# A change to a kernel

A Trainium2 kernel in Tile. Each change is traced through the code before it is run; then its result is given, and at the end why.

## The inputs

From the reference program:

~~~python
D_MODEL = 1024
BATCH = 1
SEQ = 256
DEPTH = 2
N_MIXERS = 2
N_ATTN_LAYERS = (DEPTH + 1) // 2
N_SSM_LAYERS = DEPTH // 2
D_FF = 2816
ATTN_HEADS = 16
ATTN_HEAD_DIM = 64
KV_RANK = 256
IDX_HEADS = 8
IDX_HEAD_DIM = 64
TOPK_MAX = 256
Q_BLOCK = 128
ATTN_Q_DIM = ATTN_HEADS * ATTN_HEAD_DIM
ATTN_IN = ATTN_Q_DIM + KV_RANK + IDX_HEADS * IDX_HEAD_DIM + IDX_HEAD_DIM + IDX_HEADS
SSM_INNER = 2 * D_MODEL
SSM_HEAD_DIM = 64
SSM_HEADS = SSM_INNER // SSM_HEAD_DIM
SSM_GROUPS = 4
SSM_STATE = 128
SSM_CONV = 4
SSM_CHUNK = 128
SSM_CONV_DIM = SSM_INNER + 2 * SSM_GROUPS * SSM_STATE
SSM_IN = SSM_INNER + SSM_CONV_DIM + SSM_HEADS
DEEPNORM_ALPHA = (2.0 * DEPTH) ** 0.25
DEEPNORM_BETA = (8.0 * DEPTH) ** -0.25
LN_EPS = 1e-5
RMS_EPS = 1e-6
kernel_name = 'hybrid_dsa_ssd_macaron_deepnorm'
~~~

The reference program's inputs, by name, type and shape:

~~~text
x: float32 [1, 256, 1024]
ln_g: float32 [2, 3, 1024]
ln_b: float32 [2, 3, 1024]
ffn1_w_in: float32 [2, 1024, 5632]
ffn1_w_out: float32 [2, 2816, 1024]
ffn2_w_in: float32 [2, 1024, 5632]
ffn2_w_out: float32 [2, 2816, 1024]
attn_w_in: float32 [1, 1024, 1864]
attn_kv_norm: float32 [1, 256]
attn_w_uk: float32 [1, 16, 64, 256]
attn_w_uv: float32 [1, 16, 256, 64]
attn_w_out: float32 [1, 1024, 1024]
ssm_w_in: float32 [1, 1024, 5152]
ssm_conv_w: float32 [1, 4, 3072]
ssm_conv_b: float32 [1, 3072]
ssm_dt_bias: float32 [1, 32]
ssm_a_log: float32 [1, 32]
ssm_d: float32 [1, 32]
ssm_norm_g: float32 [1, 2048]
ssm_w_out: float32 [1, 2048, 1024]
~~~

## The kernel

This version passes the check below. Parts that the changes do not touch are left out, as marked.

~~~python
from contextlib import ExitStack
import numpy as np
import concourse.bass as bass
import concourse.tile as tile
from concourse import mybir
from concourse._compat import with_exitstack
from concourse.masks import make_identity
F32 = mybir.dt.float32
F32R = mybir.dt.float32r
AF = mybir.ActivationFunctionType
ALU = mybir.AluOpType
AX = mybir.AxisListType
D = 1024
SEQ = 256
DEPTH = 2
DK = D // 128
FF = 2816
NJ = FF // 128
HEADS = 16
HD = 64
KVR = 256
IH = 8
TOPK = 64
INNER = 2048
SH = 32
SG = 4
ALPHA = (2.0 * DEPTH) ** 0.25
LN_EPS = 1e-5
RMS_EPS = 1e-6
MASKED = -1e30
TAKEN = -3e38
OQ, OC, OQI, OKI, OWI = 0, 1024, 1280, 1792, 1856
OZ, OXS, OB, OCC, ODT = 0, 2048, 4096, 4608, 5120
NA_ATTN = KVR + IH + HD
class Plan:
    def __init__(self):
        self.raws, self.forms = [], []
    def raw(self, a):
        self.raws.append(a)
        return len(self.raws) - 1
    def append(self, a):
        self.forms.append((self.raw(a), None, False))
        return self.forms[-1][0]
    def sum(self, r, other, dma=False):
        self.forms.append((r, other, dma))
WIDE = 2
MOST = 2500
def ffn_plan():
    s = [(6, [[0], [1], [2], [3]]), (10, [[4], [5], [8], [9]]), (14, [[6], [7], [12], [13]]),
         (18, [[10], [11], [16], [17]])]
    return [('R', 4, []), ('R', 5, [])] + [('S', *a) for a in s], [14, 15, 20, 21, 18, 19]
def ffn_units(ws, wi, wo, wide):
    def colblk(c0):
        return wi[:, c0:c0 + 128]
    def ktile(blk):
        n = blk.shape[1]
        return blk.reshape(DK, 128, n).transpose(1, 0, 2)
    def out_unit(j):
        ws.append(wo[j * 128:(j + 1) * 128])
# ... lines 60 to 65 left out
    def quarter(j, kh):
        blk = np.concatenate([wi[:, j * 128:(j + 2) * 128], wi[:, FF + j * 128:FF + (j + 2) * 128]], axis=1)
        t = ktile(blk)
        return [t[:, k:k + 2].reshape(128, -1) for k in (4 * kh, 4 * kh + 2)]
    steps, last = ffn_plan()
    for kind, j, outs in steps:
        if kind == 'S':
            outs = list(outs)
            def out():
                for o in outs.pop(0):
                    out_unit(o)
# ... lines 77 to 85 left out
            for i in range(2):
                ws.sum(b12[i], b22[i], True)
            b21 = [ws.append(a) for a in quarter(j, 1)]
            out()
            for i in range(2):
                ws.sum(b11[i], b21[i], True)
            out()
        else:
            ws.append(ktile(colblk(j * 128)).reshape(128, -1))
            ws.append(ktile(colblk(FF + j * 128)).reshape(128, -1))
            for o in outs:
                out_unit(o)
    for j in last:
        out_unit(j)
def a_units(ws, blk, per):
    t = blk.reshape(DK, 128, -1).transpose(1, 0, 2)
    for k in range(0, DK, per):
        n = min(per, DK - k)
        ws.append(t[:, k:k + n].reshape(128, -1))
def b_units(ws, wi, c0, n):
    for c in range(c0, c0 + n * 128, 128):
        ws.append(wi[:, c:c + 128].reshape(DK, 128, 128).transpose(1, 0, 2).reshape(128, -1))
def attn_units(ws, wi, uk, uv, wo):
    blk = np.concatenate([wi[:, OC:OC + KVR], wi[:, OWI:OWI + IH], wi[:, OKI:OKI + HD]], axis=1)
# ... lines 110 to 114 left out
    for w in (ukt, uvt):
        for r in range(2):
            ws.append(w[r * 128:(r + 1) * 128])
    b_units(ws, wi, OQ + 512, 4)
    for k in range(8):
        ws.append(wo[k * 128:(k + 1) * 128])
def ssd_units(ws, wi, wo):
    def zcol(g):
        return wi[:, OZ + g * 512:OZ + (g + 1) * 512]
    def out(g, k0, k1):
        for k in range(4 * g + k0, 4 * g + k1):
            ws.append(wo[k * 128:(k + 1) * 128])
    def xs(g, i0, i1):
        b_units(ws, wi, OXS + g * 512 + i0 * 128, i1 - i0)
# ... lines 129 to 142 left out
WARM = 3
FILL = 2
def all_units(v):
    ws = Plan()
    ffn_units(ws, v['ffn1_w_in'][0], v['ffn1_w_out'][0], WIDE)
    attn_units(ws, v['attn_w_in'][0], v['attn_w_uk'][0], v['attn_w_uv'][0], v['attn_w_out'][0])
    ffn_units(ws, v['ffn2_w_in'][0], v['ffn2_w_out'][0], WIDE)
    ffn_units(ws, v['ffn1_w_in'][1], v['ffn1_w_out'][1], WIDE)
    ssd_units(ws, v['ssm_w_in'][0], v['ssm_w_out'][0])
    ffn_units(ws, v['ffn2_w_in'][1], v['ffn2_w_out'][1], WIDE)
    return ws
class Weights:
    def __init__(self, nc, raw_tile, split_pool, src, widths, forms, slots, raws):
        self.nc, self.raw_tile, self.sp, self.src = nc, raw_tile, split_pool, src
        self.widths, self.forms, self.slots, self.raws = widths, forms, slots, raws
# ... lines 158 to 168 left out
        for u, f in enumerate(forms):
            self.prior[u] = last.get(f[0], (-1, None))
            last[f[0]] = (u, u)
            if f[1] is not None:
                last[f[1]] = (last.get(f[1], (-1, None))[0], u)
            for r in f[:2]:
                if r is not None:
                    self.uses[r] = self.uses.get(r, 0) + 1
    def parts(self, u):
        w = self.widths[self.forms[u][0]]
        return [(0, w // 2), (w // 2, w // 2)] if u == 0 else [(0, w)]
    def load(self):
        r = self.loaded
        w = self.widths[r]
        t = self.raw_tile("raw")
        for c, n in self.parts(0) if r == 0 else [(0, w)]:
            self.nc.sync.dma_start(t[:, c:c + n], bass.AP(tensor=self.src.tensor, offset=self.offs[r] + c,
                                                          ap=[[w, 128], [1, n]]))
        self.raw[r] = t
        self.loaded += 1
    def used(self, r):
        self.uses[r] -= 1
        if not self.uses[r]:
            self.raw.pop(r)
            self.dead += 1
    def owe(self, cols):
        self.debt += cols
    def product(self):
        self.debt = max(self.debt - 2400, 0)
    def add(self, u):
        r, other, _ = self.forms[u]
        self.nc.gpsimd.dma_start(self.raw[r], self.raw[other], accum_op=ALU.add)
        self.used(other)
        self.added.add(u)
        self.adds.remove(u)
    def early(self):
        for u in self.adds[:8]:
            r, other, _ = self.forms[u]
            form, use = self.prior[u]
            if max(r, other) < self.loaded and max(form, -1) < self.made and form not in self.late \
                    and (use is None or use < self.summed):
                self.add(u)
    def sum(self):
        u = self.summed
        r, other, dma = self.forms[u]
        while self.loaded <= max(r, other or 0):
            self.load()
        if other is not None and u not in self.added:
            held = [i for i, v in enumerate(self.late) if self.forms[v][0] == r]
            if held:
                self.lows(len(self.late) - 1 - held[-1])
            if dma:
                self.add(u)
            else:
                self.nc.vector.tensor_add(self.raw[r], self.raw[r], self.raw[other])
                self.owe(self.widths[r])
                self.used(other)
        self.summed += 1
    def sums(self, ahead=2):
        self.early()
        while self.summed < min(self.n, self.made + ahead):
            u = self.summed
            form = self.prior[u][0]
            if self.forms[u][1] is not None and u not in self.added and (form >= self.made or form in self.late):
                return
            self.sum()
        self.early()
    def make(self, between=None):
# ... lines 237 to 242 left out
        h = self.sp.tile([128, 1024], F32R, name=f"wh{u}", tag="wh", bufs=self.slots)
        lo = self.sp.tile([128, 1024], F32R, name=f"wl{u}", tag="wl", bufs=self.slots)
        for c, n in self.parts(u):
            if u in self.scale:
                nc.scalar.activation(h[:, c:c + n], raw[:, c:c + n], AF.Copy, scale=self.scale[u])
            else:
                nc.scalar.copy(h[:, c:c + n], raw[:, c:c + n])
            if between:
                nc.vector.tensor_sub(lo[:, c:c + n], raw[:, c:c + n], h[:, c:c + n].bitcast(F32))
                if not c:
                    between()
        if u in self.by_dma:
# ... lines 255 to 258 left out
        else:
            self.late.append(u)
        self.hl[u] = (h, lo)
        self.made += 1
        self.owe(w)
    def lows(self, keep=0):
        while len(self.late) > max(keep, 0):
            u = self.late.pop(0)
            h, lo = self.hl[u]
            r = self.forms[u][0]
# ... lines 269 to 278 left out
    def prefetch(self):
        while self.loaded < self.nraw and self.loaded < self.dead + self.raws:
            self.load()
    def highs(self, n=1):
        while n and self.made < self.n and self.made < self.done + self.slots:
            self.make()
            n -= 1
    def pump(self, n=1, now=False, most=None, plain=False):
        now = now or not self.defer
        if not now:
            self.lows()
        while n and self.made < self.n and self.made < self.done + self.slots:
            if most is not None and self.debt > most and self.made > self.done + 5:
                break
            if plain and self.forms[self.made][1] is not None and self.summed <= self.made:
                break
            self.make()
# ... lines 296 to 300 left out
    def get(self, u):
        while self.made <= u:
            assert self.made < self.done + self.slots, (u, self.done)
            self.make()
        if u in self.late:
            self.lows(len(self.late) - 1 - self.late.index(u))
        return self.hl[u]
    def retire(self, upto):
        for u in [u for u in self.hl if u < upto]:
            self.free(u)
    def free(self, u):
        self.hl.pop(u)
        self.done += 1
def head_banks(n, per, base=0):
    return [[base + b + p + 2 * i for i in range(per)] for b in range(0, n, 2 * per) for p in range(2)]
def bcast_rows(ap, off, n):
    return bass.AP(tensor=ap.tensor, offset=ap.offset + off, ap=[[0, 128], [1, n]])
@with_exitstack
def trunk_kernel(ctx: ExitStack, tc: tile.TileContext, widths, forms, x, ln_g, ln_b, wts, kvg, convp,
                 dt_bias, a_log, d_skip, norm_g, out):
    nc = tc.nc
    SLOTS, RAWS = 10, 4
    consts = ctx.enter_context(tc.tile_pool(name="consts", bufs=1))
    ring = ctx.enter_context(tc.tile_pool(name="ring", bufs=1))
    wk = ctx.enter_context(tc.tile_pool(name="wk", bufs=1))
    dram = ctx.enter_context(tc.tile_pool(name="dram", bufs=1, space=bass.MemoryType.DRAM))
    psum = ctx.enter_context(tc.tile_pool(name="psum", bufs=1, space=bass.MemoryType.PSUM))
    ctx.enter_context(tc.manual_schedule())
    cnt = [0]
    def nm(s):
        cnt[0] += 1
        return f"{s}_{cnt[0]}"
    def f4(s):
        return wk.tile([128, 1024], F32, name=nm(s), tag="f4", bufs=12)
    def f2(s):
        return wk.tile([128, 512], F32, name=nm(s), tag="f2", bufs=9)
    def f1(s):
        return wk.tile([128, 256], F32, name=nm(s), tag="f1", bufs=6)
    def r2(s):
        return wk.tile([128, 512], F32R, name=nm(s), tag="r2", bufs=10)
    def tiny(s, n=32):
        return wk.tile([128, n], F32, name=nm(s), tag=f"tiny{n}", bufs=14 if n == 32 else 4)
    def consts_w(s):
        return wk.tile([128, 64], F32, name=nm(s), tag="sp" + s, bufs=1)
    def pmm():
        return psum.tile([128, 512], F32, name=nm("pmm"), tag="pmm", bufs=2)
    spare = [0]
    def pspare(n):
        spare[0] = (spare[0] + 1) % (n + 2)
        if spare[0] < 2:
            return pmm()
        a, b = divmod(spare[0] - 2, 2)
        return psum.tile([128, 512], F32, name=nm("psp"), tag=f"acc{a}{b}", bufs=1)
    def ptr():
        return psum.tile([128, 512], F32, name=nm("ptr"), tag="ptr", bufs=2)
    W = Weights(nc, f4, ring, wts, widths, forms, SLOTS, RAWS)
    xs_ = [consts.tile([128, D], F32, name=f"x{t}") for t in range(2)]
    def load_x(eng, t, hf):
        c = slice(hf * 512, (hf + 1) * 512)
        eng.dma_start(xs_[t][:, c], x[0, t * 128:(t + 1) * 128, c])
    for t in range(2):
        load_x(nc.scalar, t, 0)
    for _ in range(2):
        W.load()
    for t in range(2):
        load_x(nc.sync, t, 1)
    for _ in range(2):
        W.load()
    half = consts.tile([128, 1], F32, name="half")
    nc.vector.memset(half, 0.5)
    nc.scalar.activation(half, half, AF.Silu)
    ident = consts.tile([128, 128], F32, name="ident")
    make_identity(nc, ident)
    warm = ptr()
    def warm_up(n):
        for i in range(n):
            nc.tensor.transpose(warm[:, (i % 4) * 128:(i % 4 + 1) * 128], ident, ident)
    warm_up(10)
    tri = consts.tile([128, 128], F32, name="tri")
# ... lines 380 to 382 left out
    after = consts.tile([128, 128], F32, name="after")
    nc.gpsimd.memset(after, 1.0)
    nc.gpsimd.affine_select(after, after, pattern=[[-1, 128]], compare_op=ALU.is_gt, fill=0.0,
                            base=0, channel_multiplier=1)
    cbias = consts.tile([128, 128], F32, name="cbias")
# ... lines 388 to 390 left out
    mhalf = consts.tile([128, 1], F32, name="mhalf")
    nc.gpsimd.memset(mhalf, -0.5)
    kvg_sb = consts.tile([128, 2], F32, name="kvg_sb")
    convp_sb = consts.tile([128, 5, 24], F32, name="convp_sb")
    dtb = consts.tile([128, SH], F32, name="dtb")
    al = consts.tile([128, SH], F32, name="al")
    ng_sb = consts.tile([128, 16], F32, name="ng_sb")
    dsk = consts.tile([128, SH], F32, name="dsk")
    def load_consts():
        for t, a in ((kvg_sb, kvg), (convp_sb, convp), (dtb, bcast_rows(dt_bias, 0, SH)),
                     (al, bcast_rows(a_log, 0, SH)), (ng_sb, norm_g), (dsk, bcast_rows(d_skip, 0, SH))):
            nc.sync.dma_start(t, a)
    def rsqrt_pool(src, eps, scale=1.0):
        n = src.shape[1]
        e = tiny("rse")
        nc.gpsimd.tensor_scalar(e[:, :n], src, float(scale), float(eps), op0=ALU.mult, op1=ALU.add)
        o = tiny("rs")
        nc.gpsimd.tensor_tensor(o[:, :n], e[:, :n], mhalf.to_broadcast([128, n]) if n > 1 else mhalf, op=ALU.pow)
        return o[:, :n]
    def split_psum(H, L, ps):
        nc.scalar.copy(H, ps)
        nc.vector.tensor_sub(L, ps, H.bitcast(F32))
    def mm3(ps, lh, ll, rh, rl, first, last, on=False):
        nc.tensor.matmul(ps, lh, rh, start=first, stop=False, skip_group_check=on)
        nc.tensor.matmul(ps, lh, rl, start=False, stop=False, skip_group_check=on)
        nc.tensor.matmul(ps, ll, rh, start=False, stop=last, skip_group_check=on)
    class XT:
        def __init__(self, ff=False):
            self.ff, self.ps, self.forms = ff, {}, {}
            self.HL = wk.tile([128, DK, 2 * SEQ], F32R, name=nm("xT"), tag="xT", bufs=1)
            self.H, self.L = self.HL[:, :, :SEQ], self.HL[:, :, SEQ:]
        def fill(self, t, hfs=(0, 1)):
            for hf in hfs:
                if self.ff:
                    ps = self.ps[t, hf] = psum.tile([128, 512], F32, name=nm("pxT"), tag=f"acc{t}{hf}", bufs=1)
                else:
                    ps = ptr()
                for i in range(4):
                    k = 4 * hf + i
                    nc.tensor.transpose(ps[:, i * 128:(i + 1) * 128], xs_[t][:, k * 128:(k + 1) * 128], ident)
                sl = (slice(None), slice(4 * hf, 4 * hf + 4), slice(t * 128, (t + 1) * 128))
                split_psum(self.H[sl], self.L[sl], ps.rearrange("p (k t) -> p k t", k=4))
        def sums(self, i):
            if not i:
                self.tmp = f4("xq")
            a, b = self.tmp[:, :512], self.tmp[:, 512:]
            def high(name, o):
                self.forms[name] = [wk.tile([128, 512], F32R, name=nm("xf"), tag="f2", bufs=9) for _ in range(2)]
                nc.scalar.copy(self.forms[name][0], o)
            def low(name, o):
                nc.vector.tensor_sub(self.forms[name][1], o, self.forms[name][0].bitcast(F32))
            if i == 0:
                nc.scalar.copy(b, self.ps[1, 0])
            elif i == 1:
                nc.vector.tensor_sub(a, b, self.ps[1, 1])
# ... lines 446 to 462 left out
        def side(self, name):
            if name in self.forms:
                H, L = self.forms[name]
                return lambda k: (H[:, k * 128:(k + 1) * 128], L[:, k * 128:(k + 1) * 128])
            t, c = int(name[1]) - 1, int(name[2]) - 1
            sl = slice(t * 128, (t + 1) * 128)
            return lambda k: (self.H[:, 4 * c + k, sl], self.L[:, 4 * c + k, sl])
    def load_ln(i):
        g, b = f4("lng"), f4("lnb")
        nc.sync.dma_start(g, bcast_rows(ln_g, i * D, D))
        nc.sync.dma_start(b, bcast_rows(ln_b, i * D, D))
        return g, b
    def layernorm(t, acc, c, gb, store=False, rest=None, mid=None, pre=None):
        g, b = gb
        st = tiny("st")
        x_ = xs_[t]
        def add(c0, c1, a):
            nc.vector.scalar_tensor_tensor(x_[:, c0:c1], a, c / ALPHA, x_[:, c0:c1], op0=ALU.mult, op1=ALU.add)
        w = D // 2 if rest is None else D // 4
        n = D // w
        for i in range(n):
            if i * w % 512 == 0:
                add(i * w, i * w + 512, acc[i * w // 512])
            if rest is not None and i == n - 1:
                add(i * w, D, rest)
            if pre and i == n - 1:
# ... lines 489 to 496 left out
        def center(sl):
            nc.vector.scalar_tensor_tensor(x_[:, sl], x_[:, sl], mv[:, 0:1], g[:, sl],
                                           op0=ALU.subtract, op1=ALU.mult)
        def scale(sl):
            nc.vector.scalar_tensor_tensor(x_[:, sl], x_[:, sl], rstd, b[:, sl], op0=ALU.mult, op1=ALU.add)
            if store:
                nc.sync.dma_start(out[0, t * 128:(t + 1) * 128, sl], x_[:, sl])
# ... lines 504 to 512 left out
    def accs(only=None):
        return {t: [psum.tile([128, 512], F32, name=nm("acc"), tag=f"acc{t}{h}", bufs=1) for h in range(2)]
                for t in range(2) if only in (None, t)}
    def proj_a(ps, xT, t, u0, n, per, retire, k0=0, k1=DK):
        for k in range(k0, k1):
            H, L = W.get(u0 + k // per)
            c = (k % per) * n
            sl = slice(t * 128, (t + 1) * 128)
            mm3(ps, xT.H[:, k, sl], xT.L[:, k, sl], H[:, c:c + n], L[:, c:c + n], k == 0, k == DK - 1)
            if retire and (k % per == per - 1 or k == DK - 1):
                W.retire(u0 + k // per + 1)
    def proj_b(ps, xT, u, retire=True):
        H, L = W.get(u)
        for k in range(DK):
            c = slice(k * 128, (k + 1) * 128)
            mm3(ps, H[:, c], L[:, c], xT.H[:, k, :], xT.L[:, k, :], k == 0, k == DK - 1)
        if retire:
            W.retire(u + 1)
    def proj_w(ps, xT, u):
        H, L = W.get(u)
        for k in range(DK):
            nc.tensor.matmul(ps, H[:, k * 128:(k + 1) * 128], xT.HL[:, k, :], start=k == 0, stop=False)
        for k in range(DK):
            nc.tensor.matmul(ps[:, :SEQ], L[:, k * 128:(k + 1) * 128], xT.H[:, k, :], start=False, stop=k == DK - 1)
        W.retire(u + 1)
    def out_k(acc, t, lh, ll, u, first, last):
        H, L = W.get(u)
        for hf in range(2):
            c = slice(hf * 512, (hf + 1) * 512)
            mm3(acc[t][hf], lh, ll, H[:, c], L[:, c], first, last)
    def tail(acc, c, gb, ks, u, lhs, first, last, hook=None, early=0, ff=False, own=False):
# ... lines 544 to 550 left out
        for t in range(2):
            for s, (i, hf) in enumerate(order[t]):
                if s == n and not t and hook:
                    hook()
                if s == n + FILL and t and not last:
                    nxt = XT(ff)
                    nxt.fill(0)
                    if own:
                        W.lows(1)
                H, L = W.get(u + i)
# ... lines 561 to 564 left out
                if t and hf:
                    W.free(u + i)
                    if s < 2 * n - 2:
                        W.highs()
                        if s < n + FILL - early and not own:
                            W.lows()
            rest = None
            if t and last:
                rest = pmm()[:, :256]
                for q, ps in enumerate((acc[t][1][:, :256], rest)):
                    ws = slice(512 + q * 256, 768 + q * 256)
                    for i, k in enumerate(ks):
                        H, L = W.get(u + i)
                        mm3(ps, *lhs(k, t), H[:, ws], L[:, ws], q == 1 and i == 0, i == n - 1)
            if t:
                W.lows(len(W.late) - 2)
            layernorm(t, acc[t], c, gb, last, rest, (lambda: W.lows(len(W.late) - 1)) if t and not last else None)
            if not t:
                W.highs(8)
                W.lows()
        return nxt
    def ffn(xT, u0, ln_i, first=False, last=False, ff=False):
        W.raws = 7
        W.defer = False
        W.debt = 0
        u = u0
        hH, hL = {}, {}
        for w in range(WIDE):
            hH[w], hL[w] = r2("hH"), r2("hL")
        queue = []
        def later(f, d=1):
            while len(queue) < d:
                queue.append([])
            queue[d - 1].append(f)
        def items():
            for f in queue.pop(0) if queue else []:
                f()
        def step(n=2, most=MOST, plain=False):
            items()
            W.pump(n, most=most, plain=plain)
        ready = {}
        def turn(w, hs):
            pt = psum.tile([128, 512], F32, name=nm("pht"), tag=f"acc1{w}", bufs=1) if w < WIDE else ptr()
            v = pt.rearrange("p (j t) -> p j t", j=2)
            for t in range(2):
                for i in range(2):
                    nc.tensor.transpose(v[:, i, t * 128:(t + 1) * 128], hs[t][:, i * 128:(i + 1) * 128], ident)
            nc.scalar.copy(hH[w], pt)
            return lambda: nc.vector.tensor_sub(hL[w], pt, hH[w].bitcast(F32))
        def glu(t, w, c, sil=None):
            g, h = (c[:, :256], c[:, 256:]) if sil is None else (sil, f1("h"))
            nc.scalar.activation(g, c[:, :256], AF.Silu)
            out_of = sil is not None and (w >= WIDE or (t and w and not first))
            if out_of:
                nc.scalar.copy(h, c[:, 256:])
            def mul():
                nc.vector.tensor_mul(h, h if out_of else c[:, 256:], g)
                W.owe(800)
                ready.setdefault(w, {})[t] = h
                if len(ready[w]) == 2:
                    later(lambda: later(turn(w, ready.pop(w))), 2)
            later(mul)
        def wide(t, w, ps, k0, k1):
            proj_a(ps, xT, t, u + 4 * w, 512, 2, t == 1, k0, k1)
        if first:
            W.make(between=lambda: xT.fill(0, [0]))
            warm_up(WARM)
            xT.fill(1, [0])
            for w in range(WIDE):
                ps = [ptr(), ptr()] if w else [pmm(), pmm()]
                for k in range(0, DK, 2):
                    for t in range(2):
                        if (w, k, t) == (0, 0, 1):
                            W.pump(1, now=True)
                        if (w, k) == (0, 2):
                            xT.fill(t, [1])
                            W.pump(1 + 2 * t, now=True)
                        if (w, k, t) == (0, 4, 1):
                            W.pump(3, now=True)
                        wide(t, w, ps[t], k, k + 2)
                    if w:
                        items()
                        W.pump(1, now=True)
                for t in range(2):
                    glu(t, w, ps[t], f1("sil"))
                if not w:
                    for i in range(8):
                        later(lambda i=i: xT.sums(i), 1 + i)
        else:
            for t in range(2):
                for w in range(WIDE):
                    ps = pmm()
                    if t:
                        for k in range(0, DK, 2):
                            wide(t, w, ps, k, k + 2)
                            if k % 4:
                                W.product()
                            if k + 2 < DK:
                                step(1)
                            W.defer = True
                    else:
                        wide(t, w, ps, 0, 5)
                        items()
                        if w == WIDE - 1:
                            W.lows()
                            xT.fill(1)
                            for i in range(8):
                                later(lambda i=i: xT.sums(i), 1 + i)
                        wide(t, w, ps, 5, DK)
                        items()
                    glu(t, w, ps, f1("sil"))
                    if t:
                        step(1)
        W.defer = True
        u += 4 * WIDE
        acc = {}
        def lhs(j, t):
            s = slice((j % 2) * 256 + t * 128, (j % 2) * 256 + (t + 1) * 128)
            return hH[j // 2][:, s], hL[j // 2][:, s]
        def out_pieces(jjs, pump=True):
            nonlocal u
            for jj in jjs:
                if not acc:
                    acc.update(accs())
                for t in range(2):
                    out_k(acc, t, *lhs(jj, t), u, jj == 0, False)
                W.product()
                u += 1
                W.retire(u)
                if pump:
                    step(most=-1)
        def product(ps, name, first):
            nonlocal u
            side = xT.side(name)
            for k in range(4):
                H, L = W.get(u + k // 2)
                c = slice((k % 2) * 512, (k % 2 + 1) * 512)
                mm3(ps, *side(k), H[:, c], L[:, c], first and not k, k == 3, not first)
            u += 2
            W.product()
            W.retire(u)
        def one(j):
            nonlocal u
            bank = pmm if j % 2 == 0 else ptr
            if j % 2 == 0:
                hH[j // 2], hL[j // 2] = r2("hH"), r2("hL")
            H, L = [a[j // 2][:, (j % 2) * 256:(j % 2 + 1) * 256] for a in (hH, hL)]
            g, h = f1("gate"), f1("h")
            def half(o):
                nonlocal u
                ps = bank()
                proj_w(ps, xT, u)
                W.product()
                u += 1
                nc.scalar.copy(o, ps[:, SEQ:])
                return lambda: nc.vector.tensor_add(o, ps[:, :SEQ], o)
            def mul():
                nc.vector.tensor_mul(h, h, g)
                W.owe(1400)
                later(lambda: nc.scalar.copy(H, h))
                later(lambda: nc.vector.tensor_sub(L, h, H.bitcast(F32)), 2)
            later(half(g))
            step(most=-1, plain=True)
            later(lambda: nc.scalar.activation(g, g, AF.Silu))
            later(half(h))
            later(mul, 2)
            step(most=-1, plain=True)
        def seven(j, outs):
            outs = list(outs)
            def out():
                out_pieces(outs.pop(0), outs or j < 18)
            w = j // 2
            for i in (w, w + 1):
                hH[i], hL[i] = r2("hH"), r2("hL")
            X, Y, Z = pmm(), pmm(), None
            c1, c2 = f4("c1"), f4("c2")
            p1, u2, u3, y5 = c1[:, :512], c1[:, 512:], c2[:, :512], c2[:, 512:]
            def c12():
                nc.vector.tensor_sub(u2, Y, u2)
                W.owe(600)
                later(lambda: glu(0, w + 1, u2))
            def c22():
                nc.vector.tensor_sub(y5, y5, u3)
                W.owe(600)
                later(lambda: glu(1, w + 1, y5))
            def c11():
                nc.vector.tensor_add(p1, Z, p1)
                W.owe(600)
                later(lambda: glu(0, w, p1))
            product(X, "A11", True)
            product(Y, "Q1", True)
            nc.scalar.copy(p1, X)
            nc.scalar.copy(y5, Y)
            step(4, most=-1)
            out()
            product(Y, "Q4", False)
            step(most=-1)
            product(X, "S2", False)
            nc.scalar.copy(u2, X)
            later(c12)
            step(most=-1)
            out()
            product(X, "S3", False)
            nc.scalar.copy(u3, X)
            later(c22)
            step(most=-1)
            Z = ptr()
            product(Z, "A12", True)
            later(c11)
            step(most=-1)
            out()
            product(X, "A22", False)
            glu(1, w, X, f1("sil"))
            step(most=-1)
            out()
        steps, ks = ffn_plan()
        for kind, j, outs in steps:
            W.raws = 9 if j < 18 else 7
            if kind == 'S':
                seven(j, outs)
            else:
                one(j)
                out_pieces(outs)
        W.lows(1)
        while queue:
            items()
        gb = load_ln(ln_i)
        if first:
            load_consts()
        return u + len(ks), tail(acc, 0.5, gb, ks, u, lhs, False, last, ff=ff, own=True)
    def attention(xT, u, ln_i):
        kiT = f1("kiT")
        cT = [r2("cT") for _ in range(2)]
        qiT = f4("qiT")
        lt, ki, qs, ss = {}, {}, {}, {}
        uq = u + 3
        def latent(t):
            ps = pmm()
            proj_a(ps[:, :NA_ATTN], xT, t, u, NA_ATTN, 3, t == 1)
            lt[t] = f2("lt")
            nc.scalar.copy(lt[t][:, :NA_ATTN], ps[:, :NA_ATTN])
            sq = f1("sq")
            ss[t] = tiny("ss")
            nc.scalar.activation(sq, lt[t][:, :KVR], AF.Square, accum_out=ss[t][:, 0:1])
        def latent_norm(t):
            rc = rsqrt_pool(ss[t][:, 0:1], RMS_EPS, 1.0 / KVR)
            ki[t] = f1("ki")
            nc.vector.tensor_copy(ki[t][:, :128].rearrange("p (a d) -> p a d", a=2),
                                  lt[t][:, KVR + IH:NA_ATTN][:, None, :].to_broadcast([128, 2, HD]))
            wi = lt[t][:, KVR:KVR + IH]
            nc.vector.tensor_scalar(wi, wi, IH ** -0.5, None, op0=ALU.mult)
            nc.vector.tensor_scalar(lt[t][:, :KVR], lt[t][:, :KVR], rc, None, op0=ALU.mult)
        def qi_wide(t, k0, k1, ps):
            proj_a(ps, xT, t, uq, 512, 2, t == 1, k0, k1)
            if k1 == DK:
                qs[t] = f2("qs")
                nc.scalar.copy(qs[t], ps)
        def latent_tr(t):
            ts_ = slice(t * 128, (t + 1) * 128)
            pt = ptr()
            for i in range(2):
                nc.tensor.transpose(pt[:, i * 128:(i + 1) * 128], lt[t][:, i * 128:(i + 1) * 128], ident)
            nc.tensor.transpose(pt[:, 256:384], ki[t][:, :128], ident)
            cf = f1("cf")
            for i in range(2):
                nc.vector.tensor_scalar(cf[:, i * 128:(i + 1) * 128], pt[:, i * 128:(i + 1) * 128],
# ... lines 831 to 833 left out
            cfv = cf.rearrange("p (r s) -> p r s", r=2)
            nc.scalar.copy(cv[0], cfv)
            nc.vector.tensor_sub(cv[1], cfv, cv[0].bitcast(F32))
        def qi_tr(t):
            pt = ptr()
            for i in range(4):
                nc.tensor.transpose(pt[:, i * 128:(i + 1) * 128], qs[t][:, i * 128:(i + 1) * 128], ident)
            nc.scalar.copy(qiT.rearrange("p (k t) -> p k t", k=4)[:, :, t * 128:(t + 1) * 128],
                           pt.rearrange("p (k t) -> p k t", k=4))
        latent(0)
        ps = pmm()
        qi_wide(0, 0, 7, ps)
        xT.fill(1)
# ... lines 847 to 850 left out
        W.raws = 4
        W.defer = True
        W.pump(3)
        ps = pmm()
        qi_wide(1, 0, 4, ps)
        qi_tr(0)
# ... lines 857 to 863 left out
        def score_pair(t, b):
            nk = 128 * (t + 1)
            per = 512 // nk
            if not b:
                score[t] = f1("sc")
            hss = head_banks(IH, per)[2 * b:2 * b + 2]
            ps = [ptr(), ptr()]
            for i in range(per):
                for q in range(2):
# ... lines 873 to 895 left out
        def topk(t, r0, r1):
            nk = 128 * (t + 1)
            sc = score[t]
            for r in range(r0, r1):
                m8 = tiny("m8")
                nc.vector.max(out=m8[:, :8], in_=sc[:, :nk])
                nc.vector.match_replace(out=sc[:, :nk], in_to_replace=m8[:, :8], in_values=sc[:, :nk],
                                        imm_value=TAKEN)
            if r1 == TOPK // 8:
                m = mb[t] = f1("mb")
                nc.vector.tensor_scalar(m[:, :nk], sc[:, :nk], -2e38, MASKED, op0=ALU.is_gt, op1=ALU.mult)
                nc.vector.tensor_add(m[:, nk - 128:nk], m[:, nk - 128:nk], cbias)
# ... lines 908 to 911 left out
        def q_tile(i):
            ps = pspare(2)
            uu = u + i if i < 4 else u + 4 + i
            proj_b(ps[:, :256], xT, uu, False)
            nc.scalar.copy(qv[i // 4][:, i % 4, :], ps[:, :256])
            W.free(uu)
            W.pump(2 if i < 4 else 1)
        def k_pair(m2):
            ps = pspare(2)
            for i in range(2):
                m = 2 * m2 + i
                for r in range(2):
                    H, L = W.get(uk + r)
                    c = slice(m * 128, (m + 1) * 128)
                    rs = slice(r * 256, (r + 1) * 256)
                    mm3(ps[:, i * 256:(i + 1) * 256], H[:, c], L[:, c], cT[0][:, rs], cT[1][:, rs], r == 0, r == 1)
            nc.scalar.copy(kT[m2 // 2][:, (m2 % 2) * 512:(m2 % 2 + 1) * 512], ps)
        def v_half(t, hf):
            ps = pspare(2)
            c = slice(hf * 512, (hf + 1) * 512)
            for r in range(2):
                H, L = W.get(uv + r)
                s = slice(r * 256 + t * 128, r * 256 + (t + 1) * 128)
                mm3(ps, cT[0][:, s], cT[1][:, s], H[:, c], L[:, c], r == 0, r == 1)
            nc.scalar.copy(v[t][:, c], ps)
        sums = [tiny("sums") for _ in range(2)]
        rsum = [tiny("rsum") for _ in range(2)]
        oT, po, lgs, pTs = {}, {}, {}, {}
        def pair_heads(t, hf, b):
            return head_banks(8, 512 // (128 * (t + 1)), 8 * hf)[2 * b:2 * b + 2]
        def logits(t, hf, b, now=True):
            hss = pair_heads(t, hf, b)
            nk, per = 128 * (t + 1), len(hss[0])
            bank = pmm if t else lambda: pspare(2)
            ps = [bank(), bank()]
            for i in range(per):
                for q in range(2):
# ... lines 949 to 956 left out
            for q in range(2):
# ... lines 958 to 962 left out
                if now:
                    exps(t, hss[q], lg[q], mx)
            return lambda: [exps(t, hss[q], lg[q], mx) for q in range(2)]
        def exps(t, hs, lg, mx):
            nk = 128 * (t + 1)
            for i, h in enumerate(hs):
                c = slice(i * nk, (i + 1) * nk)
                nc.scalar.activation(lg[:, c], lg[:, c], AF.Exp, bias=mx[:, h:h + 1], scale=-1.0,
                                     accum_out=sums[t][:, h:h + 1])
        def normalise(t, hf, b):
            hss = pair_heads(t, hf, b)
            nk = 128 * (t + 1)
            s = slice(hss[0][0], hss[1][-1] + 1)
            nc.vector.reciprocal(rsum[t][:, s], sums[t][:, s])
            for q in range(2):
                for i, h in enumerate(hss[q]):
                    c = slice(i * nk, (i + 1) * nk)
                    nc.vector.tensor_scalar(lgs[t, hf, b][q][:, c], lgs[t, hf, b][q][:, c], rsum[t][:, h:h + 1], None,
                                            op0=ALU.mult)
        def p_tr(t, hf, b):
            pTs[t, hf, b] = []
            for lg in lgs.pop((t, hf, b)):
                pt = ptr()
                for i in range(4):
                    nc.tensor.transpose(pt[:, i * 128:(i + 1) * 128], lg[:, i * 128:(i + 1) * 128], ident)
                pT = f2("pT")
                nc.scalar.copy(pT, pt)
                pTs[t, hf, b].append(pT)
        def pv(t, hf, b):
            hss = pair_heads(t, hf, b)
            if not b:
                po[t, hf] = psum.tile([128, 512], F32, name=nm("po"), tag=f"acc1{hf}", bufs=1)
            pT = pTs.pop((t, hf, b))
            for i in range(len(hss[0])):
                for kt in range(t + 1):
# ... lines 998 to 1003 left out
        def o_split(t, hf):
            oT[t, hf] = (r2("oH"), r2("oL"))
            split_psum(*oT[t, hf], po[t, hf])
        def lhs(k, t):
            s = slice((k % 4) * 128, (k % 4 + 1) * 128)
            H, L = oT[t, k // 4]
            return H[:, s], L[:, s]
        def out_part(k, hf, t):
            if not acc:
                acc.update(accs(0))
            H, L = W.get(uo + k)
            cs = slice(hf * 512, (hf + 1) * 512)
            mm3(acc[t][hf], *lhs(k, t), H[:, cs], L[:, cs], k == 0, k == 7)
        def out_both(k, t):
            for hf in range(2):
                out_part(k, hf, t)
# ... lines 1020 to 1028 left out
        topk(0, 4, 8)
        late_sc.append(score_pair(1, 1))
        q_tile(3)
        k_pair(0)
# ... lines 1033 to 1088 left out
        W.raws = 7
# ... lines 1090 to 1096 left out
        acc[1] = [psum.tile([128, 512], F32, name=nm("acc"), tag="acc10", bufs=1)]
# ... lines 1098 to 1103 left out
        acc[1].append(psum.tile([128, 512], F32, name=nm("acc"), tag="acc11", bufs=1))
# ... lines 1105 to 1122 left out
    def ssd(xT, u, ln_i):
# ... lines 1124 to 1127 left out
        scr = dram.tile([2, SH, 128], F32, name="scr")
# ... lines 1129 to 1131 left out
        def soft_a():
            for t in range(2):
                v = dtr[:, t * 32:(t + 1) * 32]
                p.tensor_add(v, v, dtb)
            p.tensor_scalar(ab, dtr, 0.0, None, op0=ALU.min)
            p.tensor_scalar(dt, dtr, 0.0, None, op0=ALU.max)
            p.tensor_sub(ab, ab, dt)
# ... lines 1139 to 1171 left out
        W.raws = 4
        W.defer = True
# ... lines 1174 to 1176 left out
        W.by_dma = set(u + i for i in (22, 26, 30, 34, 38))
        spare[0] = 0
        def z0(t, c):
            if not t and not c:
                zs[0] = f4("zs")
            ps = pspare(4)
            proj_a(ps[:, :272], xT, t, u + 3 * c, 272, 3, False)
            if t:
                for i in range(3):
                    W.free(u + 3 * c + i)
            if c == 0:
                nc.scalar.copy(dtr[:, t * 32:(t + 1) * 32], ps[:, :32])
                return lambda: nc.scalar.activation(zs[0][:, t * 512:t * 512 + 240], ps[:, 32:272], AF.Silu)
            return lambda: nc.scalar.activation(zs[0][:, t * 512 + 240:t * 512 + 512], ps[:, :272], AF.Silu)
        zps, turn = {}, [0]
        def xbank():
            turn[0] += 1
            return psum.tile([128, 512], F32, name=nm("pxs"), tag=("acc00", "acc01", "acc10")[turn[0] % 3], bufs=1)
        def z_half(g, t, i, uu):
# ... lines 1196 to 1198 left out
            for k in range(4 * i, 4 * i + 4):
                H, L = W.get(uu + k // 2)
# ... lines 1201 to 1210 left out
        def decay_load(t, g):
            M[t, g] = f4("M")
            nc.gpsimd.dma_start(M[t, g], scr[t:t + 1, g * 8:(g + 1) * 8, :].rearrange("o h l -> o (h l)")
                                .to_broadcast([128, 1024]))
        bT, cTt = f4("bT"), f4("cTt")
        late = []
        def flush():
            while late:
                nc.scalar.activation(*late.pop(0), AF.Silu)
        def conv(ps, i, out_t):
            w = convp_sb
            a = f1("cv")
            nc.scalar.activation(a, ps[:, :256], AF.Identity, bias=w[:, 4, i:i + 1], scale=w[:, 3, i:i + 1])
            flush()
            for s in range(1, 4):
                nc.vector.scalar_tensor_tensor(a[:, s:], ps[:, :256 - s], w[:, 3 - s, i:i + 1], a[:, s:],
                                               op0=ALU.mult, op1=ALU.add)
            late.append((out_t, a))
        def bc_tile(i):
            ps = xbank()
            proj_b(ps[:, :256], xT, u + 10 + i, False)
            W.free(u + 10 + i)
            dst = bT if i < 4 else cTt
            conv(ps, 16 + i, dst[:, (i % 4) * 256:(i % 4 + 1) * 256])
            W.pump(1 + i % 2)
        cbm = f4("cbm")
        cross = f2("cross")
        def cb_cross():
            pt = pspare(4)
            for g in range(SG):
                c = slice(g * 256 + 128, g * 256 + 256)
                nc.tensor.matmul(pt[:, g * 128:(g + 1) * 128], bT[:, g * 256:g * 256 + 128], cTt[:, c],
                                 start=True, stop=True)
            nc.scalar.copy(cross, pt)
        def cb(t):
            pt = pspare(4)
            for g in range(SG):
                c = slice(g * 256 + t * 128, g * 256 + (t + 1) * 128)
                nc.tensor.matmul(pt[:, g * 128:(g + 1) * 128], bT[:, c], cTt[:, c], start=True, stop=True)
            nc.vector.tensor_mul(cbm[:, t * 512:(t + 1) * 512].rearrange("p (g l) -> p g l", g=SG),
                                 pt.rearrange("p (g l) -> p g l", g=SG),
                                 tri[:, None, :].to_broadcast([128, SG, 128]))
        acc = {}
        def hv(ap):
            return ap.rearrange("p (h d) -> p h d", h=8)
        def hb(ap, g):
            return ap[:, g * 8:(g + 1) * 8][:, :, None].to_broadcast([128, 8, 64])
        def decay_seg(t, g, on_act=False):
            m = M[t, g]
            for h in range(8):
                hs = slice(h * 128, (h + 1) * 128)
                a = acs[t][:, g * 8 + h:g * 8 + h + 1]
                if on_act:
                    nc.scalar.activation(m[:, hs], m[:, hs], AF.Relu, bias=a, scale=-1.0)
                else:
                    nc.vector.tensor_scalar(m[:, hs], m[:, hs], a, 0.0, op0=ALU.subtract, op1=ALU.min)
        def decay_exp(t, g, on_act=False):
            nc.scalar.activation(M[t, g], M[t, g], AF.Exp, scale=-1.0 if on_act else 1.0)
        def decay_cb(t, g):
            mv = M[t, g].rearrange("p (h l) -> p h l", h=8)
            nc.vector.tensor_mul(mv, mv, cbm[:, None, t * 512 + g * 128:t * 512 + (g + 1) * 128]
                                 .to_broadcast([128, 8, 128]))
        yT = {}
        y, xd, xe, ss = {}, {}, {}, {}
        def x_tok(t, g):
            if t:
                pt = ptr()
            elif g < 3:
                pt = psum.tile([128, 512], F32, name=nm("pxt"), tag="acc11", bufs=1)
            else:
                pt = pmm()
            for i in range(4):
                nc.tensor.transpose(pt[:, i * 128:(i + 1) * 128], xsT[g][i][:, t * 128:(t + 1) * 128], ident)
            y[t], xd[t] = f2("xdt"), f2("xtok")
            nc.vector.tensor_mul(hv(y[t]), hv(pt), hb(dt[:, t * 32:(t + 1) * 32], g))
            nc.vector.tensor_mul(hv(xd[t]), hv(pt), hb(dsk, g))
        def x_end(g):
            xe[g] = f2("xe")
            nc.vector.tensor_mul(hv(xe[g]), hv(y[0]), hb(dend, g))
        def diag(t, g):
            m = M.pop((t, g))
            py = ptr()
            for h in range(8):
                nc.tensor.matmul(py[:, h * 64:(h + 1) * 64], m[:, h * 128:(h + 1) * 128],
                                 y[t][:, h * 64:(h + 1) * 64], start=True, stop=True)
            return py
        def carry(g):
            po = ptr()
            nc.tensor.matmul(po, cross[:, g * 128:(g + 1) * 128], xe[g], start=True, stop=True)
            nc.vector.tensor_mul(hv(xe[g]), hv(po), hb(eacs, g))
            nc.vector.tensor_add(xd[1], xd[1], xe[g])
        def gate(t, g, py):
            nc.vector.tensor_add(y[t], py, xd[t])
            nc.vector.tensor_mul(y[t], y[t], zs[g][:, t * 512:(t + 1) * 512])
        def square(t):
            ss[t] = tiny("ss")
            nc.scalar.activation(xd[t], y[t], AF.Square, accum_out=ss[t][:, 0:1])
        def root(t):
            ss[t] = rsqrt_pool(ss[t][:, 0:1], RMS_EPS, 1.0 / 512)
        def norm(t):
            nc.scalar.activation(y[t], y[t], AF.Copy, scale=ss[t])
        def y_tr(t, g):
            pt = ptr()
            for i in range(4):
                nc.tensor.transpose(pt[:, i * 128:(i + 1) * 128], y[t][:, i * 128:(i + 1) * 128], ident)
            yT[g, t] = (r2("yH"), r2("yL"))
            split_psum(*yT[g, t], pt)
        def xs_tile(g, i, uu):
            if not i:
                xsT[g] = []
            ps = xbank() if g < 3 else pmm()
            proj_b(ps[:, :256], xT, uu, False)
            W.free(uu)
            o = wk.tile([128, 256], F32, name=nm("xsT"), tag="xsT", bufs=5)
            conv(ps, g * 4 + i, o)
            xsT[g].append(o)
            W.pump(1)
        def out_piece(k, uu):
            if not acc:
                acc.update(accs())
            for t in range(2):
                H, L = yT[k // 4, t]
                s = slice(k % 4 * 128, (k % 4 + 1) * 128)
                out_k(acc, t, H[:, s], L[:, s], uu, k == 0, False)
            W.free(uu)
            W.pump(1)
# ... lines 1337 to 1378 left out
        py = {}
# ... lines 1380 to 1433 left out
        def late_y():
            y_tr(1, 3)
        def lhs(k, t):
            H, L = yT[k // 4, t]
            s = slice(k % 4 * 128, (k % 4 + 1) * 128)
            return H[:, s], L[:, s]
# ... lines 1440 to 1449 left out
_ARGS = ['x', 'ln_g', 'ln_b', 'wts', 'kvg', 'convp', 'dt_bias', 'a_log', 'd_skip', 'norm_g']
def kernel(**inputs):
# ... lines 1452 to 1468 left out
    for name in _ARGS:
        a = np.ascontiguousarray(host[name])
        arrays[f"in_{name}_dram"] = a
        args.append(nc.dram_tensor(f"in_{name}_dram", a.shape, _mybir.dt.from_np(a.dtype),
                                   kind="ExternalInput").ap())
    args.append(nc.dram_tensor("out_0_dram", (1, SEQ, D), _mybir.dt.from_np(np.dtype('float32')),
# ... lines 1475 to 1480 left out
~~~

## The check

Each version is built for the chip and then run in the instruction-level simulator with its race detector on. The run must end, and the outputs must be finite and agree with the reference within bounds. A version can fail by a data race, a semaphore race, a deadlock, NaN or inf, wrong values, a read of memory that it has not written, or a refusal by the build. The simulator fills memory that was never written with NaN and refuses most reads of bytes that still belong to an earlier tile. Tile gives a tile its slot at its first write; tiles of one tag take their slots in the order in which the code first writes them, while other ready work may be reordered; a deadlock over slots is found when the kernel is built.

## Change 1, to the kernel above

~~~diff
--- before.py
+++ after.py
@@ -351,8 +351,10 @@
             return pmm()
         a, b = divmod(spare[0] - 2, 2)
         return psum.tile([128, 512], F32, name=nm("psp"), tag=f"acc{a}{b}", bufs=1)
+    bank, held = [0], [None]
     def ptr():
-        return psum.tile([128, 512], F32, name=nm("ptr"), tag="ptr", bufs=2)
+        bank[0] = 1 - bank[0] if held[0] is None else 1 - held[0]
+        return psum.tile([128, 512], F32, name=nm("ptr"), tag=f"ptr{bank[0]}", bufs=1)
     W = Weights(nc, f4, ring, wts, widths, forms, SLOTS, RAWS)
     xs_ = [consts.tile([128, D], F32, name=f"x{t}") for t in range(2)]
     def load_x(eng, t, hf):
@@ -596,6 +598,10 @@
             while len(queue) < d:
                 queue.append([])
             queue[d - 1].append(f)
+        def soon(f):
+            if not queue:
+                queue.append([])
+            queue[0].insert(0, f)
         def items():
             for f in queue.pop(0) if queue else []:
                 f()
@@ -622,7 +628,7 @@
                 W.owe(800)
                 ready.setdefault(w, {})[t] = h
                 if len(ready[w]) == 2:
-                    later(lambda: later(turn(w, ready.pop(w))), 2)
+                    later(lambda: soon(turn(w, ready.pop(w))), 2)
             later(mul)
         def wide(t, w, ps, k0, k1):
             proj_a(ps, xT, t, u + 4 * w, 512, 2, t == 1, k0, k1)
@@ -705,14 +711,14 @@
             W.retire(u)
         def one(j):
             nonlocal u
-            bank = pmm if j % 2 == 0 else ptr
+            half_bank = pmm if j % 2 == 0 else ptr
             if j % 2 == 0:
                 hH[j // 2], hL[j // 2] = r2("hH"), r2("hL")
             H, L = [a[j // 2][:, (j % 2) * 256:(j % 2 + 1) * 256] for a in (hH, hL)]
             g, h = f1("gate"), f1("h")
             def half(o):
                 nonlocal u
-                ps = bank()
+                ps = half_bank()
                 proj_w(ps, xT, u)
                 W.product()
                 u += 1
@@ -736,9 +742,10 @@
             w = j // 2
             for i in (w, w + 1):
                 hH[i], hL[i] = r2("hH"), r2("hL")
-            X, Y, Z = pmm(), pmm(), None
+            X, Y, Z = pmm(), pmm(), ptr()
+            held[0] = bank[0]
             c1, c2 = f4("c1"), f4("c2")
-            p1, u2, u3, y5 = c1[:, :512], c1[:, 512:], c2[:, :512], c2[:, 512:]
+            u2, u3, y5 = c1[:, 512:], c2[:, :512], c2[:, 512:]
             def c12():
                 nc.vector.tensor_sub(u2, Y, u2)
                 W.owe(600)
@@ -747,13 +754,9 @@
                 nc.vector.tensor_sub(y5, y5, u3)
                 W.owe(600)
                 later(lambda: glu(1, w + 1, y5))
-            def c11():
-                nc.vector.tensor_add(p1, Z, p1)
-                W.owe(600)
-                later(lambda: glu(0, w, p1))
             product(X, "A11", True)
             product(Y, "Q1", True)
-            nc.scalar.copy(p1, X)
+            nc.scalar.copy(Z, X)
             nc.scalar.copy(y5, Y)
             step(4, most=-1)
             out()
@@ -768,15 +771,15 @@
             nc.scalar.copy(u3, X)
             later(c22)
             step(most=-1)
-            Z = ptr()
-            product(Z, "A12", True)
-            later(c11)
+            product(Z, "A12", False)
+            glu(0, w, Z, f1("sil"))
             step(most=-1)
             out()
             product(X, "A22", False)
             glu(1, w, X, f1("sil"))
             step(most=-1)
             out()
+            held[0] = None
         steps, ks = ffn_plan()
         for kind, j, outs in steps:
             W.raws = 9 if j < 18 else 7
~~~

### Trace

1. The diff, hunk by hunk.
- Hunk 1: `ptr` changes from tag "ptr" with bufs=2 to tags `ptr0` and `ptr1` with bufs=1 each. The tag is chosen by `bank[0]` and pinned by `held[0]`.
- Hunk 2: new helper `soon`, which inserts at the front of `queue[0]`.
- Hunk 3: the low half returned by `turn` is queued with `soon` instead of `later`; it touches `pt`, `hH[w]`, `hL[w]`.
- Hunk 4: the local `bank` in `one` is renamed `half_bank`, at its definition and its use.
- Hunk 5: `Z = ptr()` moves to the top of `seven`, `held[0] = bank[0]` follows, and `p1` is dropped.
- Hunk 6: `c11` is removed; `nc.scalar.copy(Z, X)` writes PSUM from PSUM.
- Hunk 7: `product(Z, "A12", False)` accumulates onto the copy, `glu` reads `Z` directly with a new `f1("sil")`, and `held[0] = None` ends `seven`.

2. Bank count. `pmm` holds 2 banks, `acc00` to `acc11` hold 4, and `ptr0` and `ptr1` hold one each: 8 banks of 2 KiB, the same total as before.

3. Alternation outside `seven`. `bank[0]` starts at 0, so `warm = ptr()` gets `ptr1` and the next call gets `ptr0`. In the first `ffn`, `xT.fill(0, [0])` takes a `ptr()` unless `ff` is set, while `warm` is written again by `warm_up(WARM)`. If it does, strict alternation puts it on the other tag, and the following `xT.fill(1, [0])` then needs the bank of `warm`, whose last write is already traced. Pairs such as `[ptr(), ptr()]` always get both tags. Some calls in `attention` and `ssd` are in lines left out.

4. The rename. `ps = half_bank()` is the only use inside `one`. `logits` keeps its own local `bank` and never indexes it, while `ptr` reads the outer list.

5. The copy's operands. `nc.scalar.copy(Z, X)` has one fp32 PSUM input in a `pmm` bank and an fp32 PSUM output in a `ptr` bank. The Trainium skill, page "PSUM — Partial Sum Buffer", gives ScalarE both read and 4-byte write access. All 512 columns and 128 partitions are written, and this is the first write of `Z`. Its neighbour `nc.scalar.copy(y5, Y)` touches another bank and SBUF.

6. Does A12 add to the copied value? `product` calls `mm3(ps, ..., first and not k, k == 3, not first)`, so with `first=False` all twelve matmuls have `start=False`, and `skip_group_check=True` turns the group check off. The same page of the Trainium skill states that ScalarE writes leave the written-bits untouched, and that a matmul without `first_mm` adds where the bit is set and overwrites where it is clear. It warns that only 0 is a safe seed without knowing the bits. `X` differs: its seed comes from `product(X, "A11", True)`. So the bit state of the bank of `Z` at each `seven` has to be traced.

7. First trip, j=6. The last `ptr()` calls before it are in `one(5)`: `half(g)` takes one tag and `half(h)` the other. `proj_w` issues `matmul(ps, H..., xT.HL[:, k, :], start=k == 0)` with `xT.HL[:, k, :]` 2*256 = 512 columns wide and 128 output partitions. The first matmul clears the bank's bits and sets all 512 columns again. `turn` for w=0 and w=1 uses tags `acc10` and `acc11` because `w < WIDE`. No `turn` for w=2 exists, as `one` writes `H` and `L` itself. `Z` therefore gets the bank of the gate half of `one(5)`, with every bit set. Its last reader `tensor_add(o, ps[:, :SEQ], o)` runs in the first `step` of `one(5)`, before the copy into `Z`.

8. Queue timing in `seven(6)`, with steps counted S1 = `step(4)`, then one per output piece: S1, out S2, S3, S4, out S5, S6, S7, out S8, S9, out S10. `glu(0, w, Z)` comes just before S7 and its `mul` runs at S7, with `out_of` true since w=3 >= 2, so `Z` is read only by the two ScalarE instructions. `c12` runs at S4, its `glu` at S5, its `mul` at S6. `c22` runs at S6, its `glu` at S7, its `mul` at S8, which completes `ready[4]` and places `turn(4)` at S10. `glu(1, 3, X)` has its `mul` at S9, which places `turn(3)` two steps later, at S1 of the next `seven`.

9. Which bank do the turns take? `held[0]` is set at S10, and set again at the top of the next `seven` before S1, so both turns get `1 - held[0]` at their time. Let `Z` of j=6 be bank b. `turn(4)` at S10 takes 1-b and sets `bank[0] = 1-b`. After `held[0] = None`, `Z = ptr()` for j=10 gives 1-(1-b) = b, and `turn(3)` at S1 takes 1-b. The same holds for j=14. For j=14, `outs or j < 18` is true at the last `out()`, so S10 runs `turn(8)` on 1-b, and j=18 gets b again. No transpose ever reaches bank b between two uses of `Z`, and no `start=True` matmul either. The bits set in step 7 stay set, and each A12 adds to A11, which is what `c11` computed as `Z + p1`.

10. Slot order on bank 1-b. `turn(4)` at S10 writes `pt` and queues its `tensor_sub(hL[w], pt, ...)`. `items` has already popped the running list, so `soon` places it at the head of the next list, the one that holds `turn(3)`. The old `pt` is thus read on VectorE before the new `pt` is first written, in code order. With `later` it would have followed `turn(3)`; `queue[0].insert(0, f)` is the line that avoids the cycle on a single slot.

11. Last trip, j=18. The final `out()` has `outs` empty and j not below 18, so no S10 runs. `turn(10)` and `turn(9)` run in `while queue: items()` with `held[0]` at None. `bank[0]` is 1-b from `turn(7)` at S1, so they take b, then 1-b. The readers of `Z` on b were traced before S7, and the low of `turn(7)` ran at S2. The next `ffn` repeats step 7, since `one(5)` writes both banks at full width.

12. Slot order on bank b and engine overlap. The new `Z` is written after the old one's reads. Tile orders the ScalarE write before the TensorE accumulation on the same tile, and no second tile shares that bank.

13. The added `f1("sil")` and `f1("h")`, tag "f1" with bufs=6. Before the change `glu(0, w, p1)` used no `f1` tile. Now `h` and `sil` of t=0 are written before S7; `sil` is free after S7, and `h` lives until `turn(w)` at the next S1. `glu(1, w, X)` adds two more before S9. The peak is three live tiles in the middle trips. At j=6 the `gate` and `h` of `one(5)` end by S3. Four of six is never exceeded. `c1[:, :512]` is now unwritten and also unread.

14. Are `hH` and `hL` ready for `out`? `soon` only moves the low earlier, and `mul` for t=1 still completes `ready[w]` at S9 as before, so `turn` keeps its position. The dropped `W.owe(600)` does not shift the weight pumping of `seven`, whose steps all pass `most=-1`; the lines of that pumping are partly left out, and `W.get` makes a missing unit on demand while a slot is free.

15. Weighing. The riskiest access is `product(Z, "A12", False)` onto ScalarE-written data. It is closed by the full-width `start=k == 0` matmul in `proj_w` together with `held[0] = bank[0]`, which keeps all other writers off that bank. The single-slot cycle is closed by `soon`. What remains is the simulator's handling of an accumulation with no starting matmul on a fresh tile, and the unseen `ptr()` callers under fixed tags. The version should pass.

Verdict before the run: it passes the check (chance of passing: 80 in 100).

### Result

The version passed the check. It also gave the right result on a Trainium2 chip.

## Why change 1 passed

A near version deadlocked:

~~~text
DeadlockException: Deadlock detected!
Tile ptr_105_826 (needed by I-827, InstMatmult from kernel.py::613) is waiting for a slot of tag 'ptr1' of pool 'psum' (bufs=1); all of that tag's slots are held by ptr_94_777.
Tile raw_108_868 (needed by I-869, InstDMACopy from kernel.py::185) is waiting for a slot of tag 'f4' of pool 'wk' (bufs=12); all of that tag's slots are held by c2_104_799, raw_106_834, raw_107_866, raw_81_588, raw_82_609, raw_83_633, raw_84_635, raw_86_660, raw_87_681, raw_90_709, raw_91_711, raw_95_785.
If the tiles on a line above must be live at the same time, raise bufs= for their tag or give some of them another tag.
[cut]
~~~

From that version to this one:

~~~diff
--- before.py
+++ after.py
@@ -599,4 +599,8 @@
                 queue.append([])
             queue[d - 1].append(f)
+        def soon(f):
+            if not queue:
+                queue.append([])
+            queue[0].insert(0, f)
         def items():
             for f in queue.pop(0) if queue else []:
@@ -625,5 +629,5 @@
                 ready.setdefault(w, {})[t] = h
                 if len(ready[w]) == 2:
-                    later(lambda: later(turn(w, ready.pop(w))), 2)
+                    later(lambda: soon(turn(w, ready.pop(w))), 2)
             later(mul)
         def wide(t, w, ps, k0, k1):
~~~

`held[0] = bank[0]` pins `ptr()` to one tag with `bufs=1` during `seven`, so successive `turn` calls share one bank. `turn(4)` writes `pt` at the last step of `seven(6)` and returns `tensor_sub(hL[w], pt, ...)`. The list for the next step already holds `turn(3)`.

With `later`, that read is appended behind `turn(3)`, whose transposes first write a new `pt` on the same tag. The message names this shape: `ptr_105_826`, needed by a matmul, waits for tag 'ptr1', held by `ptr_94_777`; line 613 of the near version is the transpose in `turn`, and while the pin holds only `turn` takes that tag, so these are two such `pt` tiles. The rule comes from the message: two live tiles of a one-slot tag cannot be placed. The read cannot move ahead, because it first writes `hL[4]` of tag "r2", which in code order follows the first write of `hH[3]`, a copy of the new `pt`. The 'f4' line is likely a consequence. `queue[0].insert(0, f)` puts the read first and frees the slot. The kernel before the change had the same `later` line, protected by `bufs=2` on tag "ptr". A deadlock found while building gives no program.

The other risk is `product(Z, "A12", False)` onto `nc.scalar.copy(Z, X)`. The Trainium skill, page "PSUM — Partial Sum Buffer", says ScalarE writes leave the written-bits alone, so the sum needs them set. The 512-column `start=k == 0` matmul of `proj_w` sets them, and the pin keeps transposes off that bank between uses of `Z`. The chip run gave the right result.

The trace in hindsight. Step 10 decided it, with steps 7 and 9 for the seed. Step 13 is right that the middle trips peak at three live tiles, but "Four of six is never exceeded" is false for the whole `ffn`: in the first `ffn`, when `one(5)` writes its `gate`, the two `h` tiles of w=1 and the `gate` and `h` of `one(4)` are still live, which makes five of six, as before the change. The numbers for `seven` hold; the bound outside it was not counted. Steps 3 and 14 rested on left-out lines. The pass settles the start-less accumulation and the unseen `ptr()` callers.

To carry over. When a rotating PSUM tag becomes fixed one-slot tags, check in code order that each tile's last read comes before the next tile's first write on that tag, deferred callbacks included. When a matmul without a start flag adds onto an engine-written seed, trace the last TensorE writer of that bank.
